# Placement of the one-hot row buffers for the dense gate matrices in the PEER stage

A Trainium2 kernel in raw Bass, reviewed for correctness before it was run.

## The reference

~~~python
import math
import jax, jax.numpy as jnp
from jax import lax
import numpy as np
D_MODEL = 1024
BATCH = 1
SEQ = 512
DEPTH = 1
DEC_BATCH = 1
DEC_SEQ = 64
PAST_LEN = 256
CHUNK = 64
Q_BLOCK = 128
MLA_HEADS = 4
QK_NOPE = 128
QK_ROPE = 64
V_HEAD = 128
Q_LORA = 768
KV_LORA = 256
ROPE_BASE = 10000.0
GMLP_HEADS = 4
GMLP_HEAD_DIM = 128
GMLP_CHUNK = 128
MLA_WIDTH = MLA_HEADS * V_HEAD
GMLP_WIDTH = GMLP_HEADS * GMLP_HEAD_DIM
D_MIX = MLA_WIDTH + GMLP_WIDTH
D_IN = Q_LORA + KV_LORA + QK_ROPE + 2 * GMLP_WIDTH
PEER_HEADS = 8
N_KEYS = 128
N_EXPERTS = N_KEYS * N_KEYS
PEER_TOPK = 16
D_KEY = 256
PEER_BLOCK = 128
DEEPNORM_ALPHA = (2 * DEPTH) ** 0.25
DEEPNORM_BETA = (8 * DEPTH) ** -0.25
EPS = 1e-6
NEG = -1e30
kernel_name = 'hymba_mla_gmlp_peer_deepnorm_stream_step'
def _layer_norm(x, g, b):
    xf = x.astype(jnp.float32)
    mu = jnp.mean(xf, axis=-1, keepdims=True)
    var = jnp.mean(jnp.square(xf - mu), axis=-1, keepdims=True)
    return ((xf - mu) * lax.rsqrt(var + EPS) * g.astype(jnp.float32) + b.astype(jnp.float32)).astype(x.dtype)
def _rms_norm(x, g):
    xf = x.astype(jnp.float32)
    ms = jnp.mean(jnp.square(xf), axis=-1, keepdims=True)
    return (xf * lax.rsqrt(ms + EPS) * g.astype(jnp.float32)).astype(x.dtype)
def _rope(x, pos):
    half = QK_ROPE // 2
    inv_freq = jnp.power(jnp.float32(ROPE_BASE), -jnp.arange(half, dtype=jnp.float32) * (2.0 / QK_ROPE))
    ang = pos.astype(jnp.float32)[:, None] * inv_freq[None, :]
    shape = (pos.shape[0],) + (1,) * (x.ndim - 3) + (half,)
    cos = jnp.cos(ang).reshape(shape)
    sin = jnp.sin(ang).reshape(shape)
    xf = x.astype(jnp.float32)
    x1, x2 = xf[..., :half], xf[..., half:]
    return jnp.concatenate([x1 * cos - x2 * sin, x2 * cos + x1 * sin], axis=-1).astype(x.dtype)
def _chunk_causal_attention(q, k, v, q_pos, k_pos):
    b, t, h, dq = q.shape
    scale = 1.0 / math.sqrt(dq)
    k_chunk = k_pos // CHUNK
    def attend(args):
        qb, qpb = args
        s = jnp.einsum('bqhd,bkhd->bhqk', qb, k).astype(jnp.float32) * scale
        mask = (qpb // CHUNK)[:, None] >= k_chunk[None, :]
        s = jnp.where(mask[None, None], s, NEG)
        p = jax.nn.softmax(s, axis=-1).astype(v.dtype)
        return jnp.einsum('bhqk,bkhd->bqhd', p, v)
    if t > Q_BLOCK and t % Q_BLOCK == 0:
        nb = t // Q_BLOCK
        qs = jnp.moveaxis(q.reshape(b, nb, Q_BLOCK, h, dq), 1, 0)
        ps = q_pos.reshape(nb, Q_BLOCK)
        o = lax.map(attend, (qs, ps))
        return jnp.moveaxis(o, 0, 1).reshape(b, t, h, v.shape[-1])
    return attend((q, q_pos))
def _gmlp_mixer(u, v, g_v, b_v, w_s, b_s):
    b, t, _ = u.shape
    u = jax.nn.gelu(u)
    v = _layer_norm(jax.nn.gelu(v), g_v, b_v)
    npad = (-t) % GMLP_CHUNK
    vp = jnp.pad(v, ((0, 0), (0, npad), (0, 0)))
    nc = (t + npad) // GMLP_CHUNK
    vp = vp.reshape(b, nc, GMLP_CHUNK, GMLP_HEADS, GMLP_HEAD_DIM)
    blk = jnp.arange(GMLP_CHUNK) // CHUNK
    mask = blk[:, None] >= blk[None, :]
    ws = jnp.where(mask[None], w_s, jnp.zeros_like(w_s))
    mixed = jnp.einsum('hij,bnjhd->bnihd', ws, vp) + jnp.transpose(b_s)[None, None, :, :, None]
    mixed = mixed.reshape(b, nc * GMLP_CHUNK, GMLP_WIDTH)[:, :t]
    return u * mixed, v
def _peer(h, w_pq, sub_keys, peer_u, peer_v):
    b, t, d = h.shape
    n = b * t
    npad = (-n) % PEER_BLOCK
    hf = jnp.pad(h.reshape(n, d), ((0, npad), (0, 0))).reshape(-1, PEER_BLOCK, d)
    def one_block(xb):
        q = (xb @ w_pq).reshape(PEER_BLOCK, PEER_HEADS, 2, D_KEY // 2)
        s = jnp.einsum('thpd,hpnd->thpn', q, sub_keys).astype(jnp.float32)
        s_top, i_top = lax.top_k(s, PEER_TOPK)
        cand = s_top[:, :, 0, :, None] + s_top[:, :, 1, None, :]
        cidx = i_top[:, :, 0, :, None] * N_KEYS + i_top[:, :, 1, None, :]
        cand = cand.reshape(PEER_BLOCK, PEER_HEADS, PEER_TOPK * PEER_TOPK)
        cidx = cidx.reshape(PEER_BLOCK, PEER_HEADS, PEER_TOPK * PEER_TOPK)
        f_s, f_pos = lax.top_k(cand, PEER_TOPK)
        e_idx = jnp.take_along_axis(cidx, f_pos, axis=-1)
        g = jax.nn.softmax(f_s, axis=-1).astype(xb.dtype)
        act = jax.nn.gelu(jnp.einsum('thkd,td->thk', peer_u[e_idx], xb))
        return jnp.einsum('thk,thkd->td', g * act, peer_v[e_idx])
    out = lax.map(one_block, hf).reshape(-1, d)[:n]
    return out.reshape(b, t, d)
def _layer(x, c, cache_ckv, cache_kr, w_ada, b_ada, w_in, g_q, g_kv, w_uq, w_uk, w_uv, g_v, b_v,
           w_s, b_s, g_out_a, g_out_b, w_o, ln1_g, ln1_b, w_pq, sub_keys, peer_u, peer_v, ln2_g, ln2_b):
    b, t, _ = x.shape
    past = 0 if cache_ckv is None else cache_ckv.shape[1]
    pos = past + jnp.arange(t, dtype=jnp.int32)
    mod = jax.nn.silu(c) @ w_ada + b_ada
    sh1, sc1, gt1, sh2, sc2, gt2 = jnp.split(mod[:, None, :], 6, axis=-1)
    h = x * (1 + sc1) + sh1
    z = h @ w_in
    o1 = Q_LORA
    o2 = o1 + KV_LORA
    o3 = o2 + QK_ROPE
    o4 = o3 + GMLP_WIDTH
    cq_raw, ckv_raw, kr_raw = z[..., :o1], z[..., o1:o2], z[..., o2:o3]
    gu, gv = z[..., o3:o4], z[..., o4:]
    cq = _rms_norm(cq_raw, g_q)
    q = (cq @ w_uq).reshape(b, t, MLA_HEADS, QK_NOPE + QK_ROPE)
    q = jnp.concatenate([q[..., :QK_NOPE], _rope(q[..., QK_NOPE:], pos)], axis=-1)
    ckv = _rms_norm(ckv_raw, g_kv)
    kr = _rope(kr_raw, pos)
    if cache_ckv is None:
        ckv_all, kr_all = ckv, kr
    else:
        ckv_all = jnp.concatenate([cache_ckv, ckv], axis=1)
        kr_all = jnp.concatenate([cache_kr, kr], axis=1)
    n_keys = ckv_all.shape[1]
    k_pos = jnp.arange(n_keys, dtype=jnp.int32)
    k_nope = (ckv_all @ w_uk).reshape(b, n_keys, MLA_HEADS, QK_NOPE)
    val = (ckv_all @ w_uv).reshape(b, n_keys, MLA_HEADS, V_HEAD)
    k = jnp.concatenate([k_nope, jnp.broadcast_to(kr_all[:, :, None, :], (b, n_keys, MLA_HEADS, QK_ROPE))], axis=-1)
    a_out = _chunk_causal_attention(q, k, val, pos, k_pos).reshape(b, t, MLA_WIDTH)
    b_out, v_rows = _gmlp_mixer(gu, gv, g_v, b_v, w_s, b_s)
    mix = jnp.concatenate([_rms_norm(a_out, g_out_a), _rms_norm(b_out, g_out_b)], axis=-1) @ w_o
    x1 = _layer_norm(DEEPNORM_ALPHA * x + (1 + gt1) * mix, ln1_g, ln1_b)
    h2 = x1 * (1 + sc2) + sh2
    f = _peer(h2, w_pq, sub_keys, peer_u, peer_v)
    x2 = _layer_norm(DEEPNORM_ALPHA * x1 + (1 + gt2) * f, ln2_g, ln2_b)
    return x2, ckv, kr, v_rows
def setup_inputs(seed: int = 0) -> dict:
    key = jax.random.key(seed)
    ks = iter(jax.random.split(key, 40))
    def nrm(shape, s=1.0):
        return jax.random.normal(next(ks), shape, jnp.float32) * s
    L = DEPTH
    D = D_MODEL
    return {
        'x_prompt': nrm((BATCH, SEQ, D)),
        'x_sample': nrm((DEC_BATCH, DEC_SEQ, D)),
        'cache_ckv': nrm((L, DEC_BATCH, PAST_LEN, KV_LORA)),
        'cache_krope': nrm((L, DEC_BATCH, PAST_LEN, QK_ROPE)),
        'c_prompt': nrm((BATCH, D)),
        'c_sample': nrm((DEC_BATCH, D)),
        'ln_in_g': 1.0 + nrm((D,), 0.05),
        'ln_in_b': nrm((D,), 0.02),
        'w_ada': nrm((L, D, 6 * D), 0.2 * D ** -0.5),
        'b_ada': nrm((L, 6 * D), 0.01),
        'w_in': nrm((L, D, D_IN), D ** -0.5),
        'g_q': 1.0 + nrm((L, Q_LORA), 0.05),
        'g_kv': 1.0 + nrm((L, KV_LORA), 0.05),
        'w_uq': nrm((L, Q_LORA, MLA_HEADS * (QK_NOPE + QK_ROPE)), Q_LORA ** -0.5),
        'w_uk': nrm((L, KV_LORA, MLA_HEADS * QK_NOPE), KV_LORA ** -0.5),
        'w_uv': nrm((L, KV_LORA, MLA_HEADS * V_HEAD), DEEPNORM_BETA * KV_LORA ** -0.5),
        'g_v': 1.0 + nrm((L, GMLP_WIDTH), 0.05),
        'b_v': nrm((L, GMLP_WIDTH), 0.02),
        'w_s': nrm((L, GMLP_HEADS, GMLP_CHUNK, GMLP_CHUNK), 0.5 * GMLP_CHUNK ** -0.5),
        'b_s': 1.0 + nrm((L, GMLP_HEADS, GMLP_CHUNK), 0.01),
        'g_out_a': 1.0 + nrm((L, MLA_WIDTH), 0.05),
        'g_out_b': 1.0 + nrm((L, GMLP_WIDTH), 0.05),
        'w_o': nrm((L, D_MIX, D), DEEPNORM_BETA * D_MIX ** -0.5),
        'ln1_g': 1.0 + nrm((L, D), 0.05),
        'ln1_b': nrm((L, D), 0.02),
        'w_pq': nrm((L, D, PEER_HEADS * D_KEY), D ** -0.5),
        'sub_keys': nrm((L, PEER_HEADS, 2, N_KEYS, D_KEY // 2), (D_KEY // 2) ** -0.5),
        'peer_u': nrm((L, N_EXPERTS, D), D ** -0.5),
        'peer_v': nrm((L, N_EXPERTS, D), DEEPNORM_BETA),
        'ln2_g': 1.0 + nrm((L, D), 0.05),
        'ln2_b': nrm((L, D), 0.02),
    }
def reference(x_prompt, x_sample, cache_ckv, cache_krope, c_prompt, c_sample, ln_in_g, ln_in_b,
              w_ada, b_ada, w_in, g_q, g_kv, w_uq, w_uk, w_uv, g_v, b_v, w_s, b_s, g_out_a, g_out_b,
              w_o, ln1_g, ln1_b, w_pq, sub_keys, peer_u, peer_v, ln2_g, ln2_b):
    hp = _layer_norm(x_prompt, ln_in_g, ln_in_b)
    hs = _layer_norm(x_sample, ln_in_g, ln_in_b)
    ckv_p, kr_p, ckv_s, kr_s, gv_s = [], [], [], [], []
    for l in range(DEPTH):
        lw = (w_ada[l], b_ada[l], w_in[l], g_q[l], g_kv[l], w_uq[l], w_uk[l], w_uv[l], g_v[l], b_v[l],
              w_s[l], b_s[l], g_out_a[l], g_out_b[l], w_o[l], ln1_g[l], ln1_b[l], w_pq[l], sub_keys[l],
              peer_u[l], peer_v[l], ln2_g[l], ln2_b[l])
        hp, ckv_new_p, kr_new_p, _ = _layer(hp, c_prompt, None, None, *lw)
        hs, ckv_new_s, kr_new_s, v_new_s = _layer(hs, c_sample, cache_ckv[l], cache_krope[l], *lw)
        ckv_p.append(ckv_new_p)
        kr_p.append(kr_new_p)
        ckv_s.append(ckv_new_s)
        kr_s.append(kr_new_s)
        gv_s.append(v_new_s)
    return (hp, hs, jnp.stack(ckv_p), jnp.stack(kr_p), jnp.stack(ckv_s), jnp.stack(kr_s), jnp.stack(gv_s))
_drawn_inputs = setup_inputs
def setup_inputs(seed=0):
    import zlib
    import numpy as np
    out = dict(_drawn_inputs(seed))
    spreads = {}
    factors = {'b_v': 2.973, 'b_s': 3.676, 'ln2_b': 2.773}
    for name, (base, spread) in spreads.items():
        noise = np.random.default_rng([zlib.crc32(name.encode()), seed]).standard_normal(out[name].shape)
        drawn = base * np.exp(spread * noise) if base else spread * noise
        out[name] = __import__('jax').numpy.asarray(drawn.astype(out[name].dtype))
    for name, factor in factors.items():
        out[name] = (out[name] * factor).astype(out[name].dtype)
    return out
~~~

## The kernel before

This version read memory that it had not written, or went out of bounds:

~~~text
RuntimeError: Attempt to read data for sbuf tensor h2_tok_119 (id: 76) accessed memory that's potentially conflicting with
  - one_i_110 (line 104, 
~~~

Parts that the change does not touch are left out, as marked.

~~~python
from contextlib import ExitStack
import concourse.bass as bass
from concourse import mybir
F32 = mybir.dt.float32
F32R = mybir.dt.float32r
U32 = mybir.dt.uint32
ALU = mybir.AluOpType
ACT = mybir.ActivationFunctionType
AX = mybir.AxisListType
P = 128
D = 1024
KD = D // P
SEQ, DEC, PAST = 512, 64, 256
T = SEQ + DEC
H = T // 2
HALVES = ((0, H), (H, T))
TILES = [(t * P, P) for t in range(SEQ // P)] + [(SEQ, DEC)]
NT = len(TILES)
SAMPLE = NT - 1
CHUNK = 64
HEADS, NOPE, ROPE, VH = 4, 128, 64, 128
QL, KVL = 768, 256
QK, CK = QL // P, KVL // P
GH = 4
KEYS = SEQ + PAST + DEC
NEW = SEQ + PAST
VT = 7
PH, NK, TOPK = 8, 128, 16
HP = 2 * PH
SLOTS = PH * TOPK
EPS = 1e-6
ALPHA = 2.0 ** 0.25
SCALE = (NOPE + ROPE) ** -0.5
Z_CKV, Z_KR, Z_GU, Z_GV, Z_N = QK, QK + CK, QK + CK + 1, QK + CK + 1 + GH, QK + CK + 1 + 2 * GH
VEC_LEN = dict(ln_in_g=8, ln_in_b=8, b_ada=48, g_q=QK, g_kv=CK, g_v=GH, b_v=GH, g_out_a=HEADS,
               g_out_b=GH, ln1_g=8, ln1_b=8, c=16)
VEC_AT = {}
for _name, _n in VEC_LEN.items():
    VEC_AT[_name] = sum(VEC_LEN[k] for k in VEC_AT)
NVEC = sum(VEC_LEN.values())
C_ID, C_PERM, C_COS, C_SIN, C_IOTA = 0, P, 2 * P, 2 * P + T, 2 * P + 2 * T
C_START = C_IOTA + P
NCONST = C_START + 2 * TOPK
ROW = [TOPK // (a + 1) for a in range(TOPK)]
START = [sum(ROW[:a]) for a in range(TOPK)]
NCAND = sum(ROW)
ND = T - P
PTILES = [(t * P, min(P, ND - t * P)) for t in range((ND + P - 1) // P)] + [(ND, P)]
NPT = len(PTILES)
GS = 64
NG = ND // GS
GROUP = 4
NB = NK
NGR = NB // GROUP
PER = 2 * SLOTS // NGR
GB = 4
RING = 4
ORDER = dict(ada=48, w_in=Z_N, w_uq=6, w_o=KD, w_pq=HP)
RING_AT, SPLIT_AT = {}, {}
_g = 0
for _name, _n in ORDER.items():
    RING_AT[_name] = _g
    SPLIT_AT[_name] = _g - ORDER["ada"]
    _g += _n
WIDTH = dict(ada=KD, w_in=KD, w_uq=QK, w_o=KD, w_pq=KD)
def wait(eng, sem, value):
    if not (isinstance(value, int) and value <= 0):
        eng.wait_ge(sem, value)
def in_steps(eng, n, unroll, body):
    full = n // unroll
    for b in range(min(n, unroll)):
        body(b, b)
    if full > 2:
        with eng.Fori(1, full) as i:
            for u in range(unroll):
                body(i * unroll + u, u)
    elif full == 2:
        for u in range(unroll):
            body(unroll + u, u)
    for b in range(max(full, 1) * unroll, n):
        body(b, b - full * unroll)
class Step:
    def __init__(self, at, i=None, by=0):
        self.at, self.i, self.by = at, i, by
    def __call__(self, times=1, plus=0):
        at = self.at * times + plus
        if self.i is None:
            return at
        assert at >= 0
        return self.i * (self.by * times) + at if at else self.i * (self.by * times)
class Chain:
    def __init__(self, eng, sem):
        self.eng, self.sem, self.n = eng, sem, 0
    def __call__(self, ins):
        ins.then_inc(self.sem, 1)
        self.n += 1
        self.eng.wait_ge(self.sem, self.n)
def build(nc, a):
    with ExitStack() as ctx:
        def sem(name):
            return ctx.enter_context(nc.semaphore(name))
        base = 16512
        def at(name, shape, offset, dt=F32):
            return nc.alloc_sbuf_tensor_at(name, shape, dt, offset=base + offset)
        o = 0
        regions = {}
        for name, size in dict(consts=NCONST * 4, vecs=NVEC * 4, ones=512, mod=96 * 4, small=2048, x0=KD * T * 4,
                               hi=KD * T * 4, lo=KD * T * 4, wraw=RING * 4096, wsplit=4 * 4096,
                               z=Z_N * T * 4, tmp=KD * T * 4, rows=4 * T * 4,
                               q=6 * T * 4, k=HEADS * KEYS * 4, kr=KEYS * 4, ckv=CK * KEYS * 4,
                               p=8192).items():
            regions[name] = o
            o += (size + 31) // 32 * 32
        assert base + o <= 229344, base + o
        R = regions
        consts = at("consts_sb", [P, NCONST], R["consts"])
        vecs = at("vecs_sb", [P, NVEC], R["vecs"])
        ones = at("ones", [P, P], R["ones"])
        mod = at("mod", [P, 48, 2], R["mod"])
        silu_c = at("silu_c", [P, KD, 2], R["small"])
        stats = at("stats", [P, 2, 6], R["small"] + 64)
        meanvar = at("meanvar", [P, NT, 2], R["small"] + 128)
        rstd = at("rstd", [P, NT], R["small"] + 192)
        std = at("std", [P, NT], R["small"] + 224)
        negmax = at("negmax", [P, 32], R["small"] + 256)
        rowmax = at("rowmax", [P, 32], R["small"] + 384)
        rowsum = at("rowsum", [P, 32], R["small"] + 512)
        rinv = at("rinv", [P, 32], R["small"] + 640)
        x0T = at("x0T", [P, KD, T], R["x0"])
        act_hi = at("act_hi", [P, KD, T], R["hi"], F32R)
        act_lo = at("act_lo", [P, KD, T], R["lo"], F32R)
        w_raw = at("w_raw", [P, RING, D], R["wraw"])
        w_hi = at("w_hi", [P, 2, D], R["wsplit"], F32R)
        w_lo = at("w_lo", [P, 2, D], R["wsplit"] + 8192, F32R)
        z = at("z", [P, Z_N, T], R["z"])
        x_tok = at("x_tok", [P, NT, D], R["z"])
        val = at("val", [P, VT, HEADS * VH], R["z"])
        r_T = at("r_T", [P, KD, T], R["z"])
        h2T = at("h2T", [P, KD, T], R["z"] + KD * T * 4)
        tmp = at("tmp", [P, KD, T], R["tmp"])
        rows = at("rows", [P, 4, T], R["rows"])
        qT = at("qT", [P, 6, T], R["q"])
        kT = at("kT", [P, HEADS, KEYS], R["k"])
        krT = at("krT", [P, KEYS], R["kr"])
        ckvT = at("ckvT", [P, CK, KEYS], R["ckv"])
        sq = at("sq", [P, KD, T], R["q"])
        prob = at("prob", [P, 2, SEQ], R["p"])
        probT = at("probT", [P, 2, 4, P], R["p"] + 4096)
        v_tok = at("v_tok", [P, NT, GH * P], R["hi"])
        wsT = at("wsT_sb", [P, GH, P], R["hi"] + 10240)
        bs = at("bs_sb", [P, GH, P], R["hi"] + 12288)
        w_uk = at("w_uk_sb", [P, CK, HEADS * NOPE], R["lo"])
        w_uv = at("w_uv_sb", [P, CK, HEADS * VH], R["lo"] + 4096)
        o_tok = at("o_tok", [P, NT, KVL + ROPE], R["rows"])
        B = R["z"]
        skT = at("skT_sb", [P, HP, NK], B)
        q_blk = at("q_blk", [P, 2, T], B + 8192)
        found = at("found", [P, 2, NPT, TOPK], B + 12800)
        found_i = at("found_i", [P, 2, NPT, TOPK], B + 13440, U32)
        scratch = at("scratch", [P, NK], B + 14080)
        piece = at("piece", [P, 2, NK, GS], B)
        hit = at("hit", [P, SLOTS, TOPK], B + 65536)
        o = B + 73728
        def small(name, shape, dt=F32):
            nonlocal o
            n = 4
            for x in shape[1:]:
                n *= x
            n = (n + 31) // 32 * 32
            o += n
            return at(name, shape, o - n, dt)
        cand = small("cand", [P, PH, NCAND])
        cand2 = small("cand2", [P, NCAND + 2])
        fin = small("fin", [P, PH, TOPK])
        pos = small("pos", [P, PH, TOPK], U32)
        pos_f = small("pos_f", [P, SLOTS])
        num_u = small("num_u", [P, 2, SLOTS], U32)
        num_f = small("num_f", [P, SLOTS])
        step_i = small("step_i", [P, PH, TOPK])
        diff = small("diff", [P, SLOTS])
        expo = small("expo", [P, SLOTS])
        ssum = small("ssum", [P, 16])
        chosen = small("chosen", [P, 3, SLOTS])
        assert o <= B + 81920
        top = at("top", [P, NPT, HP, TOPK], B + 90112)
        top_f = at("top_f", [P, NPT, HP, TOPK], B + 95232)
        sel = at("sel", [P, 3, ND], B + 100352)
        one_i = at("one_i", [P, 2, 8, NK], B + 81920)
        one_j = at("one_j", [P, 2, 8, NK], B + 105728)
        expert = at("expert", [P, SLOTS], B + 113920, U32)
        gate_s = at("gate_s", [P, SLOTS], B + 114432)
        assert base + B + 114944 <= 229344
        v_hi = at("v_hi", [P, GROUP, D], B, F32R)
        v_lo = at("v_lo", [P, GROUP, D], B + 16384, F32R)
        GA = GROUP * ND * 4
        ga_hi = at("ga_hi", [P, 2, GROUP, ND], B + 32768, F32R)
        ga_lo = at("ga_lo", [P, 2, GROUP, ND], B + 32768 + 2 * GA, F32R)
        gath = at("gath", [P, GB, D], B + 32768 + 4 * GA)
        assert 32768 + 4 * GA + GB * 4096 <= 86016
        h2_tok = at("h2_tok", [P, D], B + 86016)
        f_tok = at("f_tok", [P, D], B + 90112)
        g_in = at("g_in", [P, 2, NG, 2, GS], B + 94208)
        a_g = at("a_g", [P, 2, ND], B + 101376)
        ga32 = at("ga32", [P, 2, ND], B + 104960)
        act_v = at("act_v", [P, SLOTS], B + 108544)
        act_g = at("act_g", [P, SLOTS], B + 109056)
        idx8 = at("idx8", [P, 2, PER], B + 109568, U32)
        act8 = at("act8", [P, 2, PER], B + 109632)
        def quarter(x, c):
            return x[:, :, c * D // 4:(c + 1) * D // 4]
        def raw_quarter(c):
            return w_raw[:, 2 + c % 2].rearrange("p (e n) -> p e n", e=GROUP)
        y_tok = at("y_tok", [P, 2, D], B)
        gb2 = at("gb2", [P, 2, D], B + 8192)
        ident = consts[:, C_ID:C_ID + P]
        perm = consts[:, C_PERM:C_PERM + P]
        cosT = consts[:, C_COS:C_COS + T]
        sinT = consts[:, C_SIN:C_SIN + T]
        iota = consts[:, C_IOTA:C_IOTA + NK]
        def vec(name, k):
            return vecs[:, VEC_AT[name] + k:VEC_AT[name] + k + 1]
        ps = ctx.enter_context(nc.psum_tensor("ps", [P, 8, 512], F32))
        s_const, s_vec, s_cache, s_ukv, s_gm, s_sk, s_gb = map(sem, "s_const s_vec s_cache s_ukv s_gm s_sk s_gb".split())
        s_x = [sem(f"x_landed{i}") for i in range(NT)]
        s_w = [sem(f"w_landed{i}") for i in range(RING)]
        s_dve, s_act = sem("own_dve"), sem("own_act")
        names = """ones silu adaused ada var std xn xT x0e mod h32 hhi hlo whi wlo wused evac
            sqz rowsA cqrow gelu vmean vc2 vvar vvarr vn cqn cqhi cqlo ckvn krmm krr qmm qr kmm kev vmm vev
            vtt vte gmm bt sc mx ex pn pt pte pv pve rowsB rowr sqab mhi mlo m
            r1 mean1 meanr rc1 sq1 var1 varr h2 h2hi h2lo smm sev topk
            h2t h2te gd idx act wgt fsub fexp top1 chose selt sele onei eqj onej gmat gst
            uhi ulo vhi vlo amm ag ga gahi galo fmm fe dots var2 std2 wsm ax group facc ft fte r2 yt y out otr ote vot""".split()
        s = {n: sem("s_" + n) for n in names}
        s_y = [sem(f"y_written{i}") for i in range(2)]
        s_g = [sem(f"rows_landed{i}") for i in range(GB)]
        s_u = [sem(f"u_landed{i}") for i in range(2)]
        s_v = [sem(f"v_landed{i}") for i in range(2)]
        s_gi = [sem(f"gates_landed{i}") for i in range(2)]
        s_gw = [sem(f"gates_written{i}") for i in range(2)]
        gates = nc.dram_tensor("dense_gates", (NG, P, NK, GS), F32, kind="Internal").ap()
        block = ctx.enter_context(nc.Block())
        N_LIN = ORDER["w_in"] + ORDER["w_uq"] + ORDER["w_o"] + ORDER["w_pq"]
        END = {n: SPLIT_AT[n] + ORDER[n] for n in ORDER}
        def each_step(eng, step):
            mid = NGR // 2
            def pairs(first, end, half):
                with eng.Fori(0, (end - first) // 2) as i:
                    step(Step(first, i, 2), 1, half)
                    step(Step(first + 1, i, 2), 0, half)
            step(Step(0), 0, 0, "first")
            step(Step(1), 1, 0)
            step(Step(2), 0, 0)
            pairs(3, mid - 1, 0)
            step(Step(mid - 1), 1, 0, "turn")
            step(Step(mid), 0, 1)
            pairs(mid + 1, NGR - 1, 1)
            step(Step(NGR - 1), 1, 1, "last")
            step(Step(NGR), 0, 1, "tail")
        def each_eight(eng, q, body):
            n = GS // 8
            if q == 0:
                for u in range(2):
                    body(Step(u), Step(u), u)
            first = 2 if q == 0 else 0
            with eng.Fori(0, (n - first) // 2) as i:
                for u in range(2):
                    body(Step(q * n + first + u, i, 2), Step(first + u, i, 2), u)
        @block.sync
        def _(sp):
            def stream(name, dram):
                width = WIDTH[name] * P
                g0, s0 = RING_AT[name], SPLIT_AT[name]
                def load(b, u):
                    slot = (g0 + u) % RING
                    if name == "ada" or (isinstance(b, int) and g0 + b - RING < ORDER["ada"]):
                        wait(sp, s["adaused"], b + g0 - RING + 1)
                    else:
                        wait(sp, s["wlo"], b + s0 - RING + 1)
                    sp.dma_start(w_raw[:, slot, 0:width], dram[b]).then_inc(s_w[slot], 16)
                in_steps(sp, ORDER[name], RING, load)
            for name in ORDER:
                stream(name, a[name])
            for q in range(NG):
                sp.wait_ge(s["gst"], GS // 4 * (q + 1))
                sp.dma_start(gates[q], piece[:, q % 2]).then_inc(s_gw[q % 2], 16)
            def load_u(g, j, slot):
                wait(sp, s["ulo"], g(GROUP, j - 1))
                sp.dma_start(w_raw[:, slot], a["peer_uT"][g(GROUP, j)]).then_inc(s_u[slot], 16)
            def load_v(g, c):
                wait(sp, s["vlo"], g(4, c - 1))
                sp.dma_start(w_raw[:, 2 + c % 2], a["peer_vq"].rearrange("g c p n -> (g c) p n")[g(4, c)]).then_inc(s_v[c % 2], 16)
            def load_gates(g, pair):
                wait(sp, s["ga"], g(GROUP, 2 * pair + 2 - GROUP))
                src = gates.rearrange("s j (b i) t -> b j s (i t)", i=2)[g(2, pair)]
                sp.dma_start(g_in[:, pair].rearrange("p s i t -> p s (i t)"), src).then_inc(s_gi[pair], 16)
            sp.wait_ge(s["wlo"], N_LIN)
            for b in range(2):
                load_u(Step(0), b, b)
            for i in range(2):
                sp.wait_ge(s_gw[i], 16 * len(range(i, NG, 2)))
            sp.wait_ge(s["sele"], NPT - 1)
            sp.wait_ge(s["chose"], NPT)
            for pair in range(2):
                load_gates(Step(0), pair)
            load_v(Step(0), 0)
            def sp_step(g, par, half, edge=None):
                if edge == "tail":
                    return
                for j in range(GROUP):
                    if not (edge == "last" and j >= 2):
                        load_u(g, j + 2, j % 2)
                    if j == 0:
                        load_v(g, 1)
                    if j == 1 and edge != "first":
                        load_gates(g, 1)
                    if j == 3 and edge != "last":
                        load_gates(Step(g.at + 1, g.i, g.by), 0)
                for c in (2, 3, 4):
                    if not (edge == "last" and c == 4):
                        load_v(g, c)
            each_step(sp, sp_step)
            sp.wait_ge(s["fmm"], KD * NGR)
            sp.dma_start(gb2[:, 0], a["ln2_g"].partition_broadcast(P)).then_inc(s_gb, 16)
            sp.dma_start(gb2[:, 1], a["ln2_b"].partition_broadcast(P)).then_inc(s_gb, 16)
            for t, (t0, n) in enumerate(TILES):
                sp.wait_ge(s["y"], t + 1)
                dst = a["y_prompt"][t0:t0 + n] if t < SAMPLE else a["y_sample"]
                sp.dma_start(dst, y_tok[0:n, t % 2]).then_inc(s_y[t % 2], 16)
            for i in range(2):
                sp.wait_ge(s_y[i], 16 * len(TILES[i::2]))
            sp.wait_ge(s["out"], 16 * (1 + 2 * NT))
        @block.gpsimd
        def _(pool):
            pool.dma_start(vecs[:], a["vecs"]).then_inc(s_vec, 16)
            pool.dma_start(consts[:], a["consts"]).then_inc(s_const, 16)
            for t, (t0, n) in enumerate(TILES):
                src = a["x_prompt"][t0:t0 + n] if t < SAMPLE else a["x_sample"]
                pool.dma_start(x_tok[0:n, t], src).then_inc(s_x[t], 16)
            pool.dma_start(ckvT[:, :, SEQ:NEW], a["cacheT"]).then_inc(s_cache, 16)
            pool.dma_start(krT[:, SEQ:NEW], a["krcacheT"]).then_inc(s_cache, 16)
            pool.wait_ge(s["wused"], END["w_uq"])
            pool.dma_start(w_uk[:], a["w_uk"]).then_inc(s_ukv, 16)
            pool.dma_start(w_uv[:], a["w_uv"]).then_inc(s_ukv, 16)
            pool.dma_start(wsT[:], a["wsT"]).then_inc(s_gm, 16)
            pool.dma_start(bs[:], a["b_s"].partition_broadcast(P)).then_inc(s_gm, 16)
            pool.wait_ge(s["vte"], NT)
            pool.dma_start(a["new_v"], v_tok[0:DEC, SAMPLE, :]).then_inc(s["out"], 16)
            for t, (t0, n) in enumerate(TILES):
                pool.wait_ge(s["ote"], t + 1)
                dst_c, dst_k = (a["ckv_p"][t0:t0 + n], a["kr_p"][t0:t0 + n]) if t < SAMPLE else (a["ckv_s"], a["kr_s"])
                pool.dma_start(dst_c, o_tok[0:n, t, 0:KVL]).then_inc(s["out"], 16)
                pool.dma_start(dst_k, o_tok[0:n, t, KVL:]).then_inc(s["out"], 16)
            pool.wait_ge(s["h2"], 1)
            pool.dma_start(skT[:], a["skT"]).then_inc(s_sk, 16)
            for b in range(HP):
                slot, g = (RING_AT["w_pq"] + b) % RING, (SPLIT_AT["w_pq"] + b) % 2
                pool.wait_ge(s["whi"], SPLIT_AT["w_pq"] + b + 1)
                nc.gpsimd.tensor_tensor(w_lo[:, g], w_raw[:, slot], w_hi[:, g].bitcast(F32), ALU.subtract).then_inc(s["wlo"], 1)
            def eight_gates(g, k, w):
                pool.wait_ge(s["eqj"], g(1, 1))
                if g.i is not None:
                    pool.sem_inc(s["group"], 1)
                gate = sel[:, 2].rearrange("p (g u) -> p g u", u=8)[:, g()]
                nc.gpsimd.tensor_tensor(one_j[:, w], one_j[:, w], gate.unsqueeze(2).to_broadcast([P, 8, NK]),
                                        ALU.mult).then_inc(s["onej"], 1)
            for q in range(NG):
                each_eight(pool, q, eight_gates)
            pool.wait_ge(s["chose"], NPT)
            for i in range(2):
                pool.wait_ge(s_gw[i], 16 * len(range(i, NG, 2)))
            def pool_step(g, par, half, edge=None):
                if edge == "tail":
                    return
                table = a["peer_v"] if half else a["peer_u"]
                looped = g.i is not None
                for u in range(PER):
                    if u == 0:
                        pool.wait_ge(s["idx"], g(1, 1))
                        if looped:
                            pool.sem_inc(s["group"], 1)
                    if not (edge == "first" and u < GB):
                        pool.wait_ge(s["gd"], g(PER, u - GB + 1))
                        if looped:
                            pool.sem_inc(s["group"], 1)
                    pool.indirect_dma_start(out=gath[:, u % GB, :], out_offset=None, in_=table,
                                            in_offset=bass.IndirectOffsetOnAxis(ap=idx8[:, par, u:u + 1], axis=0)
                                            ).then_inc(s_g[u % GB], 16)
            each_step(pool, pool_step)
        @block.tensor
        def _(pe):
# ... lines 391 to 461 left out
            KH = KEYS // 2
# ... lines 463 to 560 left out
            def sub_scores(b, u):
# ... lines 562 to 564 left out
                for t, (t0, n) in enumerate(PTILES):
                    ins = mm(ps[0:n, 4 + 2 * (u % 2) + t // 4, (t % 4) * NK:(t % 4 + 1) * NK],
                             q_blk[:, u % 2, t0:t0 + n], skT[:, b, :], True, True)
                ins.then_inc(s["smm"], 1)
# ... lines 569 to 578 left out
            for q in range(NG):
                if q % 2 == 0 and q // 2 + 1 < NPT - 1:
                    transpose_choices(q // 2 + 1)
                def eight(g, k, w):
                    pe.wait_ge(s["onei"], g(1, 1))
                    pe.wait_ge(s["onej"], g(1, 1))
                    for v in range(2):
                        wait(pe, s["gst"], g(2, v - 1))
                        for u in range(4 * v, 4 * v + 4):
                            ins = mm(ps[:, 6 + v, (u % 4) * NK:(u % 4 + 1) * NK], one_j[:, w, u], one_i[:, w, u], True, True)
                        ins.then_inc(s["gmat"], 1)
                each_eight(pe, q, eight)
# ... lines 591 to 799 left out
        def _(dve):
# ... lines 801 to 829 left out
            STREAMS = ((0, SEQ, 0), (SEQ, T, 1))
# ... lines 831 to 994 left out
            def sub_tops(b):
                dve.wait_ge(s["smm"], b + 1)
                par = b % 2
                for t, (t0, n) in enumerate(PTILES):
                    top16(found[0:n, par, t], found_i[0:n, par, t],
                          ps[0:n, 4 + 2 * par + t // 4, (t % 4) * NK:(t % 4 + 1) * NK], scratch[0:n])
                step(v.tensor_copy(top[:, :, b, :], found[:, par]))
                v.tensor_copy(top_f[:, :, b, :], found_i[:, par]).then_inc(s["top1"], 1)
# ... lines 1003 to 1009 left out
            def choose(t):
# ... lines 1011 to 1052 left out
                if t == NPT - 1:
                    step(v.scalar_tensor_tensor(pos_f[0:n], chosen[0:n, 0], float(NK), chosen[0:n, 1], ALU.mult, ALU.add))
                    v.tensor_copy(expert[:], pos_f[:])
                g3 = (gate_s[:] if t == NPT - 1 else chosen[0:n, 2]).rearrange("p (h k) -> p h k", h=PH)
# ... lines 1057 to 1060 left out
            for q in range(NG):
                dve.wait_ge(s["sele"], q // 2 + 1)
                def rows_of(g, k, w):
                    wait(dve, s["gmat"], g(2, -2))
                    for c, rows8, done in ((1, one_j, "eqj"), (0, one_i, "onei")):
                        number = sel[:, c].rearrange("p (g u) -> p g u", u=8)[:, g()]
                        v.tensor_tensor(rows8[:, w], iota.unsqueeze(1).to_broadcast([P, 8, NK]),
                                        number.unsqueeze(2).to_broadcast([P, 8, NK]), ALU.is_equal).then_inc(s[done], 1)
                each_eight(dve, q, rows_of)
                if q % 2 == 1 and q // 2 + 2 < NPT:
# ... lines 1071 to 1160 left out
_OUTS = dict(y_prompt=(1, SEQ, D), y_sample=(1, DEC, D), ckv_p=(1, 1, SEQ, KVL), kr_p=(1, 1, SEQ, ROPE),
             ckv_s=(1, 1, DEC, KVL), kr_s=(1, 1, DEC, ROPE), new_v=(1, 1, DEC, GH * P))
def layout(x):
# ... lines 1164 to 1183 left out
    cos = np.tile(np.cos(angle).T, (4, 1))
    sin = np.tile(np.concatenate([-np.sin(angle).T, np.sin(angle).T]), (2, 1))
    perm = np.zeros((P, P))
    perm[np.arange(P) ^ half, np.arange(P)] = 1.0
    consts = np.concatenate([np.eye(P), perm, cos, sin, np.tile(np.arange(NK), (P, 1)),
                             np.tile(START, (P, 1)), np.tile(np.diff([0] + START), (P, 1))], axis=1).astype(np.float32)
    out = dict(
# ... lines 1191 to 1196 left out
        wsT=x["w_s"][0].transpose(2, 0, 1), b_s=x["b_s"][0].reshape(-1),
        skT=x["sub_keys"][0].transpose(3, 0, 1, 2).reshape(P, HP, NK),
        peer_uT=x["peer_u"][0].reshape(NB, P, KD, P).transpose(0, 3, 2, 1).reshape(NB, P, D),
        peer_vq=x["peer_v"][0].reshape(NGR, GROUP, P, 4, D // 4).transpose(0, 3, 2, 1, 4).reshape(NGR, 4, P, D),
        peer_u=x["peer_u"][0], peer_v=x["peer_v"][0], ln2_g=x["ln2_g"][0], ln2_b=x["ln2_b"][0])
    return {k: np.ascontiguousarray(v) for k, v in out.items()}
def kernel(**inputs):
# ... lines 1204 to 1207 left out
    a = {k: nc.dram_tensor(k, v.shape, F32, kind="ExternalInput").ap() for k, v in arrays.items()}
    for k, shape in _OUTS.items():
        a[k] = nc.dram_tensor(k, shape[-2:], F32, kind="ExternalOutput").ap()
# ... lines 1211 to 1214 left out
~~~

## The change

The PEER stage builds dense expert gates for the first 448 tokens. For each token it multiplies a gated one-hot matrix `one_j` with a one-hot matrix `one_i` on the tensor engine, eight tokens per double-buffered step. The old place of `one_i` shared bytes with `h2_tok`, which must survive the gate phase for the gathered tile. The change puts both buffers over the hi/lo weight split area, which is idle between the last `w_pq` product and the first expert-table split, so `h2_tok` keeps its bytes and no SBUF is added.

~~~diff
--- before.py
+++ after.py
@@ -184,10 +184,10 @@
         assert o <= B + 81920
         top = at("top", [P, NPT, HP, TOPK], B + 90112)
         top_f = at("top_f", [P, NPT, HP, TOPK], B + 95232)
         sel = at("sel", [P, 3, ND], B + 100352)
-        one_i = at("one_i", [P, 2, 8, NK], B + 81920)
-        one_j = at("one_j", [P, 2, 8, NK], B + 105728)
+        one_i = at("one_i", [P, 2, 8, NK], R["wsplit"])
+        one_j = at("one_j", [P, 2, 8, NK], R["wsplit"] + 8192)
         expert = at("expert", [P, SLOTS], B + 113920, U32)
         gate_s = at("gate_s", [P, SLOTS], B + 114432)
         assert base + B + 114944 <= 229344
         v_hi = at("v_hi", [P, GROUP, D], B, F32R)
~~~

## The check

The check is the build for the chip, then a run in the instruction-level simulator with its race detector on. The run must end, and the outputs must be finite and agree with the reference within bounds. The ways it can end:

A. it passes
B. a data race: two accesses to the same memory (SBUF, PSUM or DRAM) that nothing orders, a PSUM bank conflict among them
C. a semaphore race: a wait that different increments can meet, or an increment or clear that is not ordered with a wait and can change what the wait sees
D. deadlock or hang: instructions wait on each other for ever, whether the build finds the cycle, the simulator stops, or the run times out
E. NaN or inf turns up in an output or on the way
F. wrong values: finite, but they differ from the reference by more than the check allows
G. a read of memory that was never written or still holds another tile's data, or an access out of bounds
H. the build refuses the kernel: no space, an operand or instruction that the hardware rules do not allow, or a check of the builder such as low-precision accumulation
I. the chip stops the program with an error

## The review, before the run

**Sizes.** `one_i` and `one_j` are `[P, 2, 8, NK]` fp32: 2·8·128·4 = 8192 bytes each. `wsplit` has 4·4096 = 16384 bytes. `one_i` therefore covers exactly `w_hi`, and `one_j` exactly `w_lo`. Neither reaches `w_raw` or `z`.

**The old fault.** `h2_tok` spans B+86016 to B+90112, and the old `one_i` spanned B+81920 to B+90112. With `one_i` gone, the visible gate-phase buffers miss `h2_tok`: `piece` ends at B+65536, `hit` at B+73728, the small buffers by B+81920, and `top` starts at B+90112. `gath` ends at B+77824. The old `one_j` range is used later by `ga32`, `act_v`, `act_g` and `idx8`, so leaving it only removes an alias.

**Entry: are the `w_pq` readers finished before the first one-hot write?** DVE's first two steps have no effective `gmat` wait, since g(2, -2) gives -2 and 0.
- They come after every `sub_tops(b)`, each with `dve.wait_ge(s["smm"], b + 1)`, and after `dve.wait_ge(s["sele"], q // 2 + 1)`.
- The sixteenth `smm` comes from score matmuls that read `q_blk`, which is evacuated from the `w_pq` product. All PE reads of `w_hi` and `w_lo` precede it. The Trainium skill's page on TensorE also says matmuls complete in program order.
- Pool's `w_lo` subtract, which also reads `w_hi`, signals `wlo`, which the weight product needs. The ACT/Pool writers are thus ordered too.

**Exit: can the expert-table split overwrite one-hots still being read?** This deserves the least trust, because the split code is not shown and DVE ends its one-hot loop having waited for only 2·55 − 2 = 108 of 112 `gmat`.
- SP closes it. The `load_u(Step(0), b, b)` calls stand after `for q in range(NG): sp.wait_ge(s["gst"], GS // 4 * (q + 1))`, whose last value is 112.
- Each `gst` marks an evacuation of a `gmat` result. No U block lands before all 112 products have been read out, so any split that waits for `s_u` follows every PE read of `one_i` and `one_j`.
- A U block is D wide and should refill a whole split slot before PE reads it, so no one-hot bytes should remain visible.

**Ring inside the phase.** Step g uses slot g % 2, and DVE waits `gmat` ≥ 2g−2, which is both halves of step g−2. Pool waits `eqj` ≥ g+1 before its in-place multiply. PE waits `onei` and `onej` ≥ g+1. There are 2 + 6 + 6·8 = 56 steps, matching ND/8 = 56, so `sel[:, g()]` stays in range.

**PSUM.** Banks 6 and 7 alternate with v. PE waits `gst` ≥ 2g+v−1, the previous evacuation of that bank. Four starting matmuls share a bank in disjoint columns and none accumulates. The skill's PSUM page says the start flag clears bits, not data, so the earlier columns survive.

**DRAM and `piece`.** SP writes `gates[q]` after 16·(q+1) `gst`, and loads them after both `s_gw` totals. The 1024-byte overlap of `g_in` with `sel` is reused only after that point, when all `sel` readers are done.

**Choices.** NPT is 5. DVE runs choices 2, 3 and 4 after q = 1, 3 and 5. PE transposes 1, 2 and 3 at q = 0, 2 and 4. `sele` reaches 4, as SP requires.

**Types and numerics.** The one-hots stay F32 tensors with the same shapes. F32 and F32R tensors already share bytes elsewhere, such as `piece` and `v_hi`. The arithmetic is unchanged.

**Left open.** Hidden code might use `w_hi` or `w_lo` as scratch during the gate phase. The previous run stopped at an `h2_tok` read, so it does not vouch for what follows, and the eight-token evacuation is not shown.

Chances: A 77, B 6, C 2, D 2, E 1, F 6, G 4, H 1, I 1.

Forecast: A

## The result

The version passed the check.

## Why

The change alters only two addresses. The earlier version stopped on a read of `h2_tok` that conflicted with `one_i`, and this version passes, so that shared placement was the blocking fault. The old `one_i` ran from B+81920 to B+90112. Its second slot (w = 1) began at B+86016 and was byte for byte the same as `h2_tok`.

**New home.** `one_i` and `one_j` are 2·8·128·4 = 8192 bytes each. They sit at `R["wsplit"]` and `R["wsplit"] + 8192`, in a region of `4 * 4096` bytes, so they meet only `w_hi` and `w_lo`. An offset of 4096 for `one_j` would have put its slot 0 on slot 1 of `one_i`.

**Entry.** DVE's first one-hot writes have no effective `gmat` wait. They follow `dve.wait_ge(s["smm"], b + 1)` for the last score block. Those scores read `q_blk`, which comes from the `w_pq` products, so PE has finished with `w_hi` and `w_lo` by then.

**Exit.** DVE leaves its one-hot loop having waited for only 108 of 112 `gmat`. The visible guard is on SP. `sp.wait_ge(s["gst"], GS // 4 * (q + 1))` reaches 112 at q = 6, and `load_u(Step(0), b, b)` comes after that loop. A split that starts from a landed U block therefore follows every product made from the one-hots. If those first loads stood above the `gst` loop, this order would be lost: `sp.wait_ge(s["wlo"], N_LIN)` speaks only for the linear weights. Whether that would have raced depends on split code that is not printed; it was not run.

**Inside the phase.** Step g uses slot g % 2. `wait(dve, s["gmat"], g(2, -2))` asks for both halves of step g−2, the last reader of that slot. A wait of g(2, -4) would let DVE rewrite a slot that PE may still be reading (not run). Pool's in-place multiply waits `eqj`, and PE waits both `onei` and `onej`. The step count is 2 + 6 + 6·8 = 56, which matches ND/8.

**The freed range.** `ga32`, `act_v`, `act_g`, `idx8` and `act8` lie wholly or partly where the old `one_j` was. Moving `one_j` away removes an overlap there; the one it adds, with `w_lo`, is the new home described above.

The evidence does not settle which order carries the exit in the unprinted lines: the wait on the landed U block, the splitting engine's own program order, or both. Nor does it show where `h2_tok` is written, so the damage in the earlier version is known only as the conflict the message names.

## On a chip

The pass is a simulator pass, and no run on a chip is shown. The Trainium skill's PSUM page says that two engines in one bank and quadrant at once raise an error on trn2, whichever bytes they touch. In the gate phase each group of one-hot products waits until the previous gate evacuation of its bank, 6 or 7, has counted in `gst`; the evacuation's own lines are not printed.

## The review in hindsight

The forecast was right. The deciding step was the exit check: it noticed that DVE's waits in its one-hot loop stop at 108 of 112, did not accept them as cover, and found the order in SP's program instead, where "The `load_u(Step(0), b, b)` calls stand after" the full `gst` count. It also marked the split code as unseen and left room for hidden use of `w_hi` or `w_lo` in the gate phase.

One omission is real, though harmless. The review treats the overlap of `g_in` with `sel` but not its overlap with `top` and `top_f`. `g_in` runs from B+94208 to B+101376, so it covers the last 1024 bytes of `top` and all of `top_f`. The visible guard is `sp.wait_ge(s["chose"], NPT)`, ahead of the first `load_gates` call; the reads in `choose` and the `chose` increment are not printed.

The sentence that a U block "should refill a whole split slot" has printed support for the D-wide load alone; the split that would write the slot is not printed. The ordering argument does not need it.

## What to carry to other kernels

When a buffer is moved onto a region that is idle for one phase, check both ends: the last access of the old tenant before the first new write, and the last reader of the new tenant before the region's owner writes again. The second order may come through another engine's queue, as the visible order does here through the DMA issuer's wait on the evacuation count, so follow the data that feeds the next write. Compute start and end of every alias in bytes, because a ring slot can coincide exactly with a buffer that has to live on.
